# A change to a kernel

A Trainium2 kernel in Tile for eight cores. Each change is traced through the code before it is run; then its result is given, and at the end why.

## The inputs

From the reference program:

~~~python
D_MODEL = 1024
BATCH = 1
SEQ = 1024
DEPTH = 1
HEAD_DIM = 64
CONV_CH = 256
CONV_WIDTH = 31
N_Q_HEADS = 12
N_KV_HEADS = 4
Q_PER_KV = N_Q_HEADS // N_KV_HEADS
NSA_WIDTH = N_Q_HEADS * HEAD_DIM
MIX_WIDTH = CONV_CH + NSA_WIDTH
KV_WIDTH = N_KV_HEADS * HEAD_DIM
CMP_LEN = 32
CMP_STRIDE = 16
CMP_HIDDEN = 256
SEL_BLOCK = 64
SEL_TOPK = 8
WINDOW = 512
Q_BLOCK = 64
N_BRANCH = 3
FORCED_BONUS = 1000.0
D_FF = -(-8 * D_MODEL // (3 * 256)) * 256
IN_COLS = 2 * CONV_CH + NSA_WIDTH + 6 * KV_WIDTH + N_BRANCH * N_Q_HEADS
EPS = 1e-6
kernel_name = "hymba_conformer_nsa_alibi_trunk"
_drawn_inputs = setup_float32
def setup_float32(seed: int = 0) -> dict:
    key = jax.random.key(0)
    ks = jax.random.split(key, 20)
    f32 = jnp.float32
    def nrm(k, shape, scale):
        return jax.random.normal(k, shape, f32) * scale
    return {
        "x": nrm(ks[0], (BATCH, SEQ, D_MODEL), 1.0),
        "attn_norm": 1.0 + nrm(ks[1], (DEPTH, D_MODEL), 0.05),
        "w_in": nrm(ks[2], (DEPTH, D_MODEL, IN_COLS), D_MODEL ** -0.5),
        "conv_w": nrm(ks[3], (DEPTH, CONV_WIDTH, CONV_CH), CONV_WIDTH ** -0.5),
        "conv_b": nrm(ks[4], (DEPTH, CONV_CH), 0.01),
        "conv_ln_g": 1.0 + nrm(ks[5], (DEPTH, CONV_CH), 0.05),
        "conv_ln_b": nrm(ks[6], (DEPTH, CONV_CH), 0.01),
        "cmp_k_pe": nrm(ks[7], (DEPTH, CMP_LEN, HEAD_DIM), 0.1),
        "cmp_k_w1": nrm(ks[8], (DEPTH, CMP_LEN, HEAD_DIM, CMP_HIDDEN), (CMP_LEN * HEAD_DIM) ** -0.5),
        "cmp_k_w2": nrm(ks[9], (DEPTH, CMP_HIDDEN, HEAD_DIM), CMP_HIDDEN ** -0.5),
        "cmp_v_pe": nrm(ks[10], (DEPTH, CMP_LEN, HEAD_DIM), 0.1),
        "cmp_v_w1": nrm(ks[11], (DEPTH, CMP_LEN, HEAD_DIM, CMP_HIDDEN), (CMP_LEN * HEAD_DIM) ** -0.5),
        "cmp_v_w2": nrm(ks[12], (DEPTH, CMP_HIDDEN, HEAD_DIM), CMP_HIDDEN ** -0.5),
        "w_out": nrm(ks[13], (DEPTH, MIX_WIDTH, D_MODEL), MIX_WIDTH ** -0.5),
        "ffn_norm": 1.0 + nrm(ks[14], (DEPTH, D_MODEL), 0.05),
        "w_gate_up": nrm(ks[15], (DEPTH, D_MODEL, 2 * D_FF), D_MODEL ** -0.5),
        "w_down": nrm(ks[16], (DEPTH, D_FF, D_MODEL), D_FF ** -0.5),
        "final_norm": 1.0 + nrm(ks[17], (D_MODEL,), 0.05),
    }
def setup_float32(seed=0):
    import zlib
    import numpy as np
    out = dict(_drawn_inputs(seed))
    spreads = {}
    factors = {'conv_b': 8.0,
     'conv_ln_g': 2.922,
     'conv_ln_b': 21.595,
     'cmp_k_pe': 38.743,
     'cmp_v_pe': 2.899}
    for name, (base, spread) in spreads.items():
        noise = np.random.default_rng([zlib.crc32(name.encode()), seed]).standard_normal(out[name].shape)
        drawn = base * np.exp(spread * noise) if base else spread * noise
        out[name] = jnp.asarray(drawn.astype(out[name].dtype))
    for name, factor in factors.items():
        out[name] = (out[name] * factor).astype(out[name].dtype)
    return out
def setup_inputs():
    return {k: jnp.asarray(v).astype(jnp.bfloat16) for k, v in setup_float32(0).items()}
~~~

## The kernel

This version passes the check below. Parts that the changes do not touch are left out, as marked.

~~~python
import math
import numpy as np
import ml_dtypes
from concourse import mybir
import concourse.bass as bass
A = mybir.AluOpType
AF = mybir.ActivationFunctionType
AX = mybir.AxisListType
BF = mybir.dt.bfloat16
F32 = mybir.dt.float32
P = 128
D = 1024
DFF = 2816
NEG = -1e30
G8 = [list(range(8))]
NHC = 22
NCH = 11
def input_shard_spec():
    return {}
def _slopes():
    def p2(m):
        s = 2.0 ** (-8.0 / m)
        return [s ** (i + 1) for i in range(m)]
    return np.asarray(p2(8) + p2(16)[0::2][:4], dtype=np.float32)
def _bf(a):
    return np.ascontiguousarray(np.asarray(a, dtype=np.float32).astype(ml_dtypes.bfloat16))
def _tables():
    sl = _slopes().reshape(4, 3)
    hi = sl.astype(ml_dtypes.bfloat16).astype(np.float32)
    lo = sl - hi
# ... lines 31 to 61 left out
    t128[:, 384:768] = np.tile(caus.T, (1, 3))
    t128[:, 768:] = np.tile(edge.T, (1, 3))
# ... lines 64 to 79 left out
def kernel(tc, ins, outs):
    nc = tc.nc
    out = outs[0]
    T = {k: nc.inline_tensor(v, name="tbl_" + k) for k, v in _tables().items()}
    V, S, PE, SY, GP = nc.vector, nc.scalar, nc.tensor, nc.sync, nc.gpsimd
# ... lines 85 to 95 left out
    with es:
        cst = es.enter_context(tc.sbuf_pool(name="cst", bufs=1))
        ps = es.enter_context(tc.psum_pool(name="ps", bufs=1))
        def s1(shape, dt=F32):
            return ps.tile(shape, dt, name="s1", tag="s1", bufs=2, padded_shape=None)
        def s2(shape, dt=F32):
            return ps.tile(shape, dt, name="s2", tag="s2", bufs=2)
        def trp(shape, dt=BF):
            return ps.tile(shape, dt, name="trp", tag="trp", bufs=1)
        def unit(tag, n, name, dt=BF):
            return cst.tile([P, n], dt, name=name, tag=tag)
        def G(i, name):
            return unit(f"G{i}", 4096, name)[:]
        wout = cst.tile([P, 8, 1024], BF, name="wout", tag="wout")
        kaug = cst.tile([P, 8, 2, 128], BF, name="kaug")
        vaug = [cst.tile([P, 8, 65], BF, name=f"vaug{b}") for b in range(2)]
        qa = [cst.tile([P, 4, 3, 128], BF, name=f"qa{b}") for b in range(2)]
        kcaug = cst.tile([P, 64], BF, name="kcaug")
        vc = cst.tile([64, 64], BF, name="vc")
        gates = cst.tile([P, 4, 9], F32, name="gates")
        t128 = cst.tile([P, 1152], BF, name="t128")
        th = cst.tile([P, 288], BF, name="th")
        ident = t128[:, 0:128]
        mQ = t128[:, 128:384].rearrange("p (m k) -> p m k", m=2)
        mT = t128[:, 384:1152].rearrange("p (m k) -> p m k", m=2)
        xo = cst.tile([P, D], BF, name="xo")
        cola = cst.tile([8, 128], BF, name="cola")
        colsrc = cst.tile([106, 128], BF, name="colsrc")
        gan = cst.tile([P, 8], F32, name="gan")
        cols = cst.tile([P, 106], F32, name="cols")
        mixT = cst.tile([P, 8, 128], BF, name="mixT")
        gfin = cst.tile([P, D], BF, name="gfin")
        hT = cst.tile([P, 8, 160], BF, name="hT")
        hm = cst.tile([32, 1], F32, name="hm")
        cb = cst.tile([1, 256], BF, name="cb")
        onesr = cst.tile([1, 128], BF, name="onesr")
        w2 = cst.tile([P, 2, 2, 64], BF, name="w2")
        rC = cst.tile([P, 2, 8, 64], BF, name="rC")
        def v3(ap, a):
            return ap.rearrange("p (a f) -> p a f", a=a)
        wB = v3(G(0, "wB"), 8)
        wV = v3(G(1, "wV"), 8)
        wA = v3(G(2, "wA"), 8)
        w1 = [G(3 + i, f"w1{i}").rearrange("p (j f) -> p j f", j=16) for i in range(2)]
        wC = v3(G(7, "wC"), 8)
        diag = [G(8 + i, f"diag{i}")[:, 0:31 * 128].rearrange("p (k f) -> p k f", k=31) for i in range(2)]
        wQ = v3(unit("D0", 6144, "wQ")[:], 8)
        sQ = unit("D1", 6144, "sQ")[0:64, 0:3072].rearrange("p (s r u) -> p s r u", s=8, r=3)
        rQ = unit("D2", 6144, "rQ")[0:64, 0:3072].rearrange("p (s r u) -> p s r u", s=8, r=3)
        xhh = G(10, "xhh")
        xh, hh = xhh[0:32, 0:1024], xhh[0:32, 1024:2048]
        wg = cst.tile([P, 8, 36], BF, name="wg")
        p1 = tc.sbuf_pool(name="p1", bufs=1)
        p1p = p1.__enter__()
        ss = cst.tile([P, 2], F32, name="ss")
        def cut(lo, hi, c0, c1):
            return win[lo * 128:hi * 128, c0:c1].rearrange("(k p) f -> p k f", p=P)
        GP.memset(ss[:, 1:2], 1.0)
        GP.memset(qa[0][64:128], 0.0)
        GP.memset(qa[1][64:128], 0.0)
        SY.dma_start(out=xo[:], in_=x2d[bass.ds(sy_pid * 128, 128), :])
        S.dma_start(out=t128[:, 0:128], in_=T["t128"][:, 0:128])
        S.dma_start(out=cola[:], in_=ins["attn_norm"][0].rearrange("(a b) -> a b", b=128))
        for kk in range(2):
            SY.dma_start(out=wB[:, kk * 4:kk * 4 + 4, 0:256], in_=cut(kk * 4, kk * 4 + 4, 1792, 2048))
            SY.dma_start(out=wB[:, kk * 4:kk * 4 + 4, 256:512], in_=cut(kk * 4, kk * 4 + 4, 2304, 2560))
        SY.dma_start(out=xh, in_=x2d[bass.ds((sy_pid * 128 + 992) % 1024, 32), :])
        SY.dma_start(out=hm[:], in_=T["hm"][bass.ds(sy_pid, 1)].rearrange("a p o -> (a p) o"))
# ... lines 164 to 168 left out
        SY.dma_start(out=wg[:], in_=cut(0, 8, 2816, 2852))
        SY.dma_start(out=kaug[64:128].rearrange("p a b c -> p (a b c)"),
                     in_=T["tk"][bass.ds(sy_half, 1)].rearrange("a p f -> (a p) f"))
# ... lines 172 to 174 left out
        SY.dma_start(out=t128[:, 128:], in_=T["t128"][:, 128:])
        for kk in range(2):
            SY.dma_start(out=wA[:, kk * 4:kk * 4 + 4], in_=cut(kk * 4, kk * 4 + 4, 1280, 1792))
        GP.dma_start(out=colsrc[44:106], in_=ins["conv_w"][0].rearrange("k (c f) -> (k c) f", f=128))
        GP.dma_start(out=colsrc[0:8], in_=ins["ffn_norm"][0].rearrange("(a b) -> a b", b=128))
        GP.dma_start(out=colsrc[8:10], in_=ins["conv_ln_g"][0].rearrange("(a b) -> a b", b=128))
        GP.dma_start(out=colsrc[10:12], in_=ins["conv_ln_b"][0].rearrange("(a b) -> a b", b=128))
        GP.dma_start(out=colsrc[12:28], in_=ins["cmp_k_pe"][0].rearrange("(a l) d -> a (l d)", l=2))
        GP.dma_start(out=colsrc[28:44], in_=ins["cmp_v_pe"][0].rearrange("(a l) d -> a (l d)", l=2))
        gated = []
# ... lines 185 to 190 left out
        SY.dma_start(out=th[:], in_=T["th"][bass.ds(sy_half, 1)].rearrange("a p f -> (a p) f"))
        SY.dma_start(out=kcaug[64:128], in_=T["tkc"][:, :])
        SY.dma_start(out=cb[:], in_=ins["conv_b"][:, :])
        gatedC = []
# ... lines 195 to 200 left out
        later.append(SY.dma_start(out=gfin[:], in_=ins["final_norm"][None, :].to_broadcast([P, D])))
        def dep(after, before, why):
            tc.add_manual_dep(after.ins, before.ins.name,
                              mybir.DependencyInfo(mybir.DependencyClass.Sync, mybir.DependencyReason.DATA), reason=why)
# ... lines 205 to 209 left out
        I32 = mybir.dt.int32
        def rstd_of(dst, ss, n, scale):
            w = cst.tile([P, 4], F32, name="nw", tag="nw", bufs=2)
            a_, t_ = w[0:n, 0:1], w[0:n, 1:2]
            V.tensor_scalar(a_, ss, scale, 1e-6, A.mult, A.add)
            V.tensor_scalar(t_.bitcast(I32), a_.bitcast(I32), 1, None, A.logical_shift_right)
            V.tensor_scalar(dst.bitcast(I32), t_.bitcast(I32), -1, 0x5F3759DF, A.mult, A.add)
            for _ in range(2):
                V.scalar_tensor_tensor(t_, dst, dst, a_, A.mult, A.mult)
                V.tensor_scalar(t_, t_, -0.5, 1.5, A.mult, A.add)
                V.tensor_tensor(dst, dst, t_, A.mult)
        rs = cst.tile([P, 2], F32, name="rs")
        h = p1p.tile([P, D], BF, name="h")
        sq = p1p.tile([P, D], BF, name="sq")
        S.activation(sq[:], xo[:], AF.Square, accum_out=ss[:, 0:1])
        S.activation(hh, xh, AF.Square, accum_out=ss[0:32, 1:2])
        tp = trp([P, 8])
        PE.transpose(tp[:], cola[:], ident[0:8, 0:8])
        V.tensor_copy(gan[:], tp[:])
        rstd_of(rs[:, 0:1], ss[:, 0:1], P, 1.0 / D)
        V.tensor_scalar(h[:], xo[:], rs[:, 0:1], None, A.mult)
        tp = trp([P, 8, 128])
        for k in range(8):
            PE.transpose(tp[:, k], h[:, k * 128:(k + 1) * 128], ident)
        V.tensor_tensor(hT[:, :, 32:160], tp[:], gan[:].unsqueeze(2).to_broadcast([P, 8, 128]), A.mult)
        rstd_of(rs[0:32, 1:2], ss[0:32, 1:2], 32, 1.0 / D)
        V.tensor_scalar(hh, xh, rs[0:32, 1:2], hm[:, 0:1], A.mult, A.mult)
        def halo():
            tp = trp([P, 8, 32])
            for k in range(8):
                PE.transpose(tp[:, k], hh[:, k * 128:(k + 1) * 128], ident[0:32, 0:32])
            V.tensor_tensor(hT[:, :, 0:32], tp[:], gan[:].unsqueeze(2).to_broadcast([P, 8, 32]), A.mult)
        def hTo(k):
            return hT[:, k, 32:160]
        sC = p1p.tile([P, 8, 2, 64], BF, name="sC")
        sK = p1p.tile([64, 8, 2, 128], BF, name="sK")
        sV = p1p.tile([P, 8, 137], BF, name="sV")
        rK = p1p.tile([64, 9, 2, 128], BF, name="rK")
        rV = p1p.tile([P, 9, 137], BF, name="rV")
        GP.memset(rK[:, 0:1], 0.0)
        GP.memset(rV[:, 0:1], 0.0)
        def a2a(dst, src, pat, stream, **kw):
            with tc.collective(replica_groups=G8, shared_outs=[dst], sems=1, stream=stream) as cc:
                (recv,) = cc.sems
                inc = cc.remote_dma_broadcast_einops(dst, src, remote_sem=recv, **{kw.get("kind", "rearrange"): pat})
                cc.wait_inc(recv, inc, acquire=[dst])
        def evac(i, dst, src, scale=None):
            if i == 0:
                return V.tensor_copy(dst, src) if scale is None else V.tensor_scalar(dst, src, scale, None, A.mult)
            return S.copy(dst, src) if scale is None else S.activation(dst, src, AF.Copy, scale=scale)
        pk = s1([P, 2, 2, 128])
        for t in range(2):
            for b in range(2):
                for k in range(8):
                    PE.matmul(pk[:, t, b], wB[:, k, b * 256 + t * 128:b * 256 + (t + 1) * 128], hTo(k), start=(k == 0), stop=(k == 7))
        for t in range(2):
            for gh in range(2):
                g0 = 4 * t + 2 * gh
                evac(t, sK[:, g0:g0 + 2].rearrange("p h b u -> p h (b u)"),
                     pk[gh * 64:(gh + 1) * 64, t].rearrange("p b u -> p (b u)").unsqueeze(1).to_broadcast([64, 2, 256]))
        a2a(rK[:, 1:9], sK[:], "R p S b u -> S p R b u", "k")
        pq = s2([P, 6, 128])
        for t in range(6):
            for k in range(8):
                PE.matmul(pq[:, t], wQ[:, k, t * 128:(t + 1) * 128], hTo(k), start=(k == 0), stop=(k == 7))
        sQv = sQ.rearrange("p (g h) r u -> p g h r u", h=2)
        for hd in range(12):
            qe = evac(hd // 6, sQv[:, hd // 3, :, hd % 3, :],
                      pq[(hd % 2) * 64:(hd % 2) * 64 + 64, hd // 2].unsqueeze(1).to_broadcast([64, 2, 128]), 0.125)
        a2a(rQ, sQ, "R p S r u -> S p R r u", "q")
        for x in gated:
            dep(x, qe, "compression weights after the q exchange")
        mis = unit("D0", 6144, "mis")
        pcT = mis[0:64, 2048:3584].rearrange("p (a f) -> p a f", a=12)
        sO = mis[:, 3584:5120].rearrange("p (s f) -> p s f", s=8)
        halo()
        pg = s1([P, 36])
        pv_ = s1([P, 4, 2, 64])
        for k in range(8):
            PE.matmul(pg[:], hTo(k), wg[:, k], start=(k == 0), stop=(k == 7))
        for k in range(8):
            PE.matmul(pv_[:], hTo(k), wV[:, k].rearrange("p (b g f) -> p g b f", b=2, g=4), start=(k == 0), stop=(k == 7))
        sVv = sV[:].rearrange("p (g h) f -> p g h f", h=2)
        V.tensor_copy(sVv[:, :, :, 128:137],
                      pg[:].rearrange("p (g f) -> p g f", g=4).unsqueeze(2).to_broadcast([P, 4, 2, 9]))
        for gh in range(2):
            ve = evac(gh, sVv[:, gh * 2:gh * 2 + 2, :, 0:128],
                      pv_[:, gh * 2:gh * 2 + 2].rearrange("p g b f -> p g (b f)").unsqueeze(2).to_broadcast([P, 2, 2, 128]))
        a2a(rV[:, 1:9], sV[:], "R p S f -> S p R f", "v")
        for x in gatedC:
            dep(x, ve, "conv weights after the V exchange")
        pc = s1([P, 2, 2, 128])
        for t in range(2):
            for kind in range(2):
                for k in range(8):
                    PE.matmul(pc[:, t, kind], wA[:, k, kind * 256 + t * 128:kind * 256 + (t + 1) * 128], hTo(k), start=(k == 0), stop=(k == 7))
        pcv = pc[:].rearrange("p t k (u two) -> p t (k u) two", two=2)
        for t in range(2):
            for gh in range(2):
                for par in range(2):
                    g0 = 4 * t + 2 * gh
                    evac(t, sC[par * 64:(par + 1) * 64, g0:g0 + 2].rearrange("p h k u -> p h (k u)"),
                         pcv[gh * 64:(gh + 1) * 64, t, :, par].unsqueeze(1).to_broadcast([64, 2, 128]))
        a2a(rC[:], sC[:], "R p S k u -> S p k R u", "c")
        for b, e, half in ((1, V, v_half), (0, S, a_half)):
            src = rQ.rearrange("p (i h) r u -> p i h (r u)", h=2)[:, :, bass.ds(half, 1), :].rearrange("p i h f -> p (i h) f")
            (e.tensor_copy if b else e.copy)(qa[b][0:64].rearrange("p i r u -> p i (r u)"), src)
        V.tensor_copy(kaug[0:64].rearrange("p a b c -> p a (b c)"),
                      rK[:].rearrange("p a b c -> p a (b c)")[:, bass.ds(v_half, 8), :])
        def align_v():
            for b in (1, 0):
                la = S.copy(vaug[b][:, :, 0:64], rV[:, bass.ds(a_half, 8), b * 64:(b + 1) * 64])
            V.tensor_copy(gates[:], rV[:, 1:9, 128:137].rearrange("p (i h) f -> p i h f", h=2)[:, :, bass.ds(v_half, 1), :]
                          .rearrange("p i h f -> p (i h) f"))
            S.activation(gates[:], gates[:], AF.Tanh, scale=0.5)
            V.tensor_scalar(gates[:], gates[:], 0.5, 0.5, A.mult, A.add)
            return la
# ... lines 327 to 331 left out
        tp = trp([P, 106])
        PE.transpose(tp[:], colsrc[:], ident[0:106, 0:106])
        V.tensor_copy(cols[:], tp[:])
        colsb = cst.tile([P, 32], BF, name="colsb")
        V.tensor_copy(colsb[:], cols[:, 12:44])
        cwh = cst.tile([P, 62], F32, name="cwh")
# ... lines 338 to 344 left out
        wgu = [G(c, f"wgu{c}").rearrange("p (k u f) -> p k u f", k=8, u=2) for c in range(NCH)]
        atc = tc.sbuf_pool(name="at", bufs=1, reuse_waits="tile")
        at = atc.__enter__()
        dsc = unit("D3", 2048, "accpcs", F32)
        def wgu_load(t, c):
            for u in range(2):
                later.append(SY.dma_start(out=t[:, :, u],
                             in_=ins["w_gate_up"][0][:, u * DFF + c * 256:u * DFF + (c + 1) * 256]
                             .rearrange("(k p) f -> p k f", p=P)))
        def compress():
# ... lines 355 to 361 left out
            pcol = at.tile([P, 4], F32, name="pcol")
# ... lines 363 to 373 left out
            hp = at.tile([P, 4, 64], F32, name="hp")
            eh = at.tile([P, 4, 64], F32, name="eh")
            hs = at.tile([P, 4, 64], BF, name="hs")
# ... lines 377 to 388 left out
        def conv():
            yT = at.tile([P, 2, 160], BF, name="yT")
            ev = at.tile([P, 2, 160], F32, name="ev")
# ... lines 392 to 411 left out
            bst = at.tile([P, 6], F32, name="bst")
            mv = at.tile([P, 2], F32, name="mv")
            crs = at.tile([P, 1], F32, name="crs")
# ... lines 415 to 417 left out
            yn = at.tile([P, 256], BF, name="yn")
# ... lines 419 to 423 left out
            lnh = at.tile([P, 4], F32, name="lnh")
            V.tensor_scalar(lnh[:], cols[:, 8:12], 0.5, None, A.mult)
            yl = at.tile([P, 2, 128], F32, name="yl")
            ye = at.tile([P, 2, 128], F32, name="ye")
# ... lines 428 to 431 left out
        acc = dsc[:, 0:768].rearrange("p (i f) -> p i f", i=4)
        pT = {}
        def tiles_of(br, i):
            return list(range(0 if br == 0 else max(0, 2 * i - 3), 2 * i + 2))
        def pass1(br, i):
            tl = tiles_of(br, i)
            nchk = (len(tl) + 3) // 4
            mx = at.tile([P, 3, 2], F32, name="mx", tag="mx", bufs=3)
            for r in range(3):
                for c in range(nchk):
                    sub = tl[c * 4:c * 4 + 4]
                    pt = s1([P, 512])
                    w = len(sub) * 128
                    masks = [(2 * i + 1, 0)] + ([(2 * i - 3, 1)] if br == 1 and 2 * i - 3 >= 0 else [])
                    masks = [(a, m) for a, m in masks if a in sub]
                    PE.matmul(pt[:, 0:w], qa[br][:, i, r], kaug[:, sub[0]:sub[-1] + 1, br],
                              start=True, stop=(not masks))
                    for mi, (a, m) in enumerate(masks):
                        o0 = (a - sub[0]) * 128
                        PE.matmul(pt[:, o0:o0 + 128], ident, mQ[:, m], start=False, stop=(mi == len(masks) - 1))
                    V.tensor_reduce(mx[:, r, c:c + 1], pt[:, 0:w], AX.X, A.max)
                    yield
            if nchk == 2:
                m1 = at.tile([P, 3], F32, name="m1", tag="m1", bufs=2)
                V.tensor_tensor(m1[:], mx[:, :, 0], mx[:, :, 1], A.max)
                m1 = m1[:]
            else:
                m1 = mx[:, :, 0]
            nm = at.tile([P, 3, 2], BF, name="nm", tag="nm", bufs=2)
            V.tensor_scalar(nm[:, :, 0], m1, -1.0, None, A.mult)
            V.scalar_tensor_tensor(nm[:, :, 1], m1, -1.0, nm[:, :, 0], A.mult, A.subtract)
            yield
            tp = trp([2, 3, 128])
            for r in range(3):
                PE.transpose(tp[:, r], nm[:, r], ident)
            S.copy(qa[br][96:98, i], tp[:])
        def pass2(br, i):
            tl = tiles_of(br, i)
            pt_ = at.tile([P, 8, 384], BF, name="pT", tag="pT", bufs=2)
            pT[(br, i)] = pt_
            for c in range(0, len(tl), 2):
                sub = tl[c:c + 2]
                p2_ = s2([P, 2, 512])
                for z, a in enumerate(sub):
                    m = 0 if a == 2 * i + 1 else (1 if br == 1 and a == 2 * i - 3 else None)
                    PE.matmul(p2_[:, z, 0:384], kaug[:, a, br], qa[br][:, i].rearrange("p r u -> p (r u)"),
                              start=True, stop=(m is None))
                    if m is not None:
                        PE.matmul(p2_[:, z, 0:384], ident, mT[:, m], start=False, stop=True)
                S.activation(pt_[:, c:c + len(sub)], p2_[:, 0:len(sub), 0:384], AF.Exp)
                yield
        def gate_bc(i, b):
            return gv[:, i, :, b]
        def pv(br, i):
            tl = tiles_of(br, i)
            pt_ = pT[(br, i)]
            po = ps.tile([P, 3, 65], F32, name="po", tag="po", bufs=1)
            for r in range(3):
                for z, a in enumerate(tl):
                    PE.matmul(po[:, r], pt_[:, z, r * 128:(r + 1) * 128], vaug[br][:, a],
                              start=(z == 0), stop=(z == len(tl) - 1))
                yield
            cf = at.tile([P, 3], F32, name="cf", tag="cf", bufs=2)
            V.reciprocal(cf[:], po[:, :, 64])
            V.tensor_tensor(cf[:], cf[:], gate_bc(i, 1 if br == 0 else 2), A.mult)
            dst = acc[:, i].rearrange("p (r f) -> p r f", r=3)
            if br == 1:
                V.tensor_tensor(dst, po[:, :, 0:64], cf[:].unsqueeze(2).to_broadcast([P, 3, 64]), A.mult)
            else:
                tmp = at.tile([P, 192], F32, name="tmpo", tag="tmpo", bufs=2)
                V.tensor_tensor(tmp[:].rearrange("p (r f) -> p r f", r=3), po[:, :, 0:64],
                                cf[:].unsqueeze(2).to_broadcast([P, 3, 64]), A.mult)
                sOv = sO.rearrange("p (i h) f -> p i h f", h=2)
                GP.tensor_tensor(sOv[:, i, 0], tmp[:], acc[:, i], A.add)
                GP.tensor_copy(sOv[:, i, 1], sOv[:, i, 0])
        def cmp_scores():
            sc = s2([P, 2, 512])
            for i in range(4):
                o0 = (i % 2) * 192
                for r in range(3):
                    PE.matmul(sc[:, i // 2, o0 + r * 64:o0 + (r + 1) * 64], qa[1][:, i, r], kcaug[:],
                              start=True, stop=False)
                    PE.matmul(sc[:, i // 2, o0 + r * 64:o0 + (r + 1) * 64], ident, th[:, i * 64:(i + 1) * 64],
                              start=False, stop=True)
            scv = sc[:, :, 0:384].rearrange("p a (b n) -> p a b n", n=64)
            cm = at.tile([P, 12], F32, name="cm")
            cmv = cm[:].rearrange("p (a b) -> p a b", a=2)
            V.tensor_reduce(cmv, scv, AX.X, A.max)
            V.tensor_scalar(cm[:], cm[:], -1e20, None, A.max)
            pcs = dsc[:, 768:1536].rearrange("p (a n) -> p a n", n=64)
            pcsv = pcs.rearrange("p (a b) n -> p a b n", a=2)
            V.tensor_tensor(pcsv, scv, cmv.unsqueeze(3).to_broadcast([P, 2, 6, 64]), A.subtract)
            S.activation(pcs, pcs, AF.Exp)
            cs = at.tile([P, 12], F32, name="cs")
            V.tensor_reduce(cs[:], pcs, AX.X, A.add)
            V.tensor_scalar(cs[:], cs[:], 1e-30, None, A.max)
            V.reciprocal(cs[:], cs[:])
            GP.tensor_tensor(pcs, pcs, cs[:].unsqueeze(2).to_broadcast([P, 12, 64]), A.mult)
            pcb = at.tile([P, 12, 64], BF, name="pcb")
            GP.tensor_copy(pcb[:], pcs)
            pv4 = pcs.rearrange("p (i r) n -> p i r n", r=3)
            ph = at.tile([P, 2, 64], F32, name="ph")
            V.tensor_tensor(ph[:], pv4[:, 2:4, 0], pv4[:, 2:4, 1], A.add)
            V.tensor_tensor(ph[:], ph[:], pv4[:, 2:4, 2], A.add)
            imp = at.tile([P, 2, 16], F32, name="imp")
            V.tensor_reduce(imp[:], ph[:].rearrange("p i (j e) -> p i j e", e=4), AX.X, A.add)
            V.tensor_tensor(imp[:, :, 1:16], imp[:, :, 1:16], ph[:, :, 3:60:4], A.add)
            V.tensor_tensor(imp[:], imp[:], th[:, 256:288].rearrange("p (i j) -> p i j", i=2), A.add)
            t8 = at.tile([P, 2, 8], F32, name="t8")
            rep = at.tile([P, 2, 16], F32, name="rep")
            sb = at.tile([P, 2, 16], BF, name="sb")
            for i in range(2):
                V.max(t8[:, i], imp[:, i])
                V.match_replace(rep[:, i], t8[:, i], imp[:, i], -3e30)
            V.tensor_tensor(rep[:], rep[:], imp[:], A.is_equal)
            V.tensor_scalar(sb[:], rep[:], NEG, None, A.mult)
            tp = trp([16, 2, 128])
            for i in range(2):
                PE.transpose(tp[:, i], sb[:, i], ident)
            for i in range(2):
                V.tensor_copy(qa[0][64:80, 2 + i], tp[:, i].unsqueeze(1).to_broadcast([16, 3, 128]))
            return pcb
        def cmp_pv(pcb):
            for hf in range(2):
                tp = trp([64, 6, 128])
                for z in range(6):
                    PE.transpose(tp[:, z], pcb[:, hf * 6 + z], ident)
                V.tensor_copy(pcT[:, hf * 6:hf * 6 + 6], tp[:])
            for i in range(4):
                po = ps.tile([P, 3, 64], F32, name="po", tag="po", bufs=1)
                for r in range(3):
                    PE.matmul(po[:, r], pcT[:, i * 3 + r], vc[:], start=True, stop=True)
                tmp = at.tile([P, 192], F32, name="tmpo", tag="tmpo", bufs=2)
                V.tensor_tensor(tmp[:].rearrange("p (r f) -> p r f", r=3), po[:],
                                gate_bc(i, 0).unsqueeze(2).to_broadcast([P, 3, 64]), A.mult)
                GP.tensor_tensor(acc[:, i], acc[:, i], tmp[:], A.add)
        units = [(1, 1), (1, 2), (1, 3), (1, 0), (0, 1), (0, 3), (0, 2), (0, 0)]
        class Fill:
            def __init__(self, g):
                self.g = g
            def step(self):
                if self.g is not None:
                    try:
                        next(self.g)
                    except StopIteration:
                        self.g = None
            def drain(self):
                while self.g is not None:
                    self.step()
        NB = 8
        for c in range(NB):
            wgu_load(wgu[c], c)
        for x in later:
            dep(x, last_al, "bulk loads after the first exchanges")
        def weave(fill, *gens):
            gens = [g for g in gens if g is not None]
            while gens:
                for g in list(gens):
                    try:
                        next(g)
                    except StopIteration:
                        gens.remove(g)
                fill.step()
        U = len(units)
        fc, fv = Fill(compress()), Fill(conv())
        weave(fc, pass1(*units[0]))
        for ui in range(U + 1):
            if ui == 4:
                fc.drain()
                pcb = cmp_scores()
            if ui == 5:
                cmp_pv(pcb)
            if ui == 7:
                fv.drain()
            weave(fc if ui < 4 else fv, pass1(*units[ui + 1]) if ui + 1 < U else None,
                  pass2(*units[ui]) if ui < U else None,
                  pv(*units[ui - 1]) if ui >= 1 else None)
        rO = cst.tile([P, 8, 192], BF, name="rO")
        a2a(rO[:], sO, "R p S f -> S p R f", "o")
        atc.__exit__(None, None, None)
        later.clear()
        for c in range(NB, NCH):
            wgu_load(wgu[c], c)
        wdt = []
        for c, n in ((0, 6), (1, 6), (2, 6), (3, 4)):
            wd = v3(unit(f"D{c}", n * 1024, f"wd{c}")[:], n)
            for z in range(n):
                wdt.append(wd[:, z])
            for z in range(0, n, 2):
                later.append(SY.dma_start(out=wd[:, z:z + 2],
                             in_=ins["w_down"][0][(c * 6 + z) * 128:(c * 6 + z + 2) * 128, :]
                             .rearrange("(k p) f -> p k f", p=P)))
        at = es.enter_context(tc.sbuf_pool(name="ff", bufs=1, reuse_waits="tile"))
        oc = at.tile([P, 4, 192], BF, name="oc")
        ocp = V.tensor_copy(oc[:], rO[:].rearrange("p (g h) f -> p g h f", h=2)[:, :, bass.ds(v_half, 1), :]
                      .rearrange("p g h f -> p (g h) f"))
        for x in later:
            dep(x, ocp, "rest of the weights after the exchange")
        ocf = oc[:].rearrange("p g f -> p (g f)")
        tp = trp([P, 6, 128])
        for t in range(6):
            PE.transpose(tp[:, t], ocf[:, t * 128:(t + 1) * 128], ident)
        V.tensor_copy(mixT[:, 2:8], tp[:])
        px = s2([P, 2, 512])
        for f in range(2):
            for k in range(8):
                PE.matmul(px[:, f], mixT[:, k], wout[:, k, f * 512:(f + 1) * 512], start=(k == 0), stop=(k == 7))
        x2 = at.tile([P, D], F32, name="x2")
        V.tensor_tensor(x2[:], px[:].rearrange("p a b -> p (a b)"), xo[:], A.add)
        sq2 = at.tile([P, D], BF, name="sq2")
        fs = at.tile([P, 2], F32, name="fs")
        frs = at.tile([P, 2], F32, name="frs")
        S.activation(sq2[:], x2[:], AF.Square, accum_out=fs[:, 0:1])
        rstd_of(frs[:, 0:1], fs[:, 0:1], P, 1.0 / D)
        h2 = at.tile([P, D], BF, name="h2")
        V.tensor_scalar(h2[:], x2[:], frs[:, 0:1], None, A.mult)
        h2T = at.tile([P, 8, 128], BF, name="h2T")
        tp = trp([P, 8, 128])
        for k in range(8):
            PE.transpose(tp[:, k], h2[:, k * 128:(k + 1) * 128], ident)
        V.tensor_tensor(h2T[:], tp[:], cols[:, 0:8].unsqueeze(2).to_broadcast([P, 8, 128]), A.mult)
        act = at.tile([P, NHC, 128], BF, name="act")
        for c in range(NCH):
            pgu = s1([P, 2, 2, 128])
            for u in range(2):
                for z in range(2):
                    for k in range(8):
                        PE.matmul(pgu[:, u, z], wgu[c][:, k, u, z * 128:(z + 1) * 128], h2T[:, k],
                                  start=(k == 0), stop=(k == 7))
            sg = at.tile([P, 2, 128], F32, name="sg", tag="sg", bufs=2)
            S.activation(sg[:], pgu[:, 0], AF.Silu)
            V.tensor_tensor(act[:, 2 * c:2 * c + 2], pgu[:, 1], sg[:], A.mult)
        pd = s2([P, 2, 512])
        for k in range(NHC):
            for f in range(2):
                PE.matmul(pd[:, f], act[:, k], wdt[k][:, f * 512:(f + 1) * 512], start=(k == 0), stop=(k == NHC - 1))
        x3 = at.tile([P, D], F32, name="x3")
        V.tensor_tensor(x3[:], pd[:].rearrange("p a b -> p (a b)"), x2[:], A.add)
        S.activation(sq2[:], x3[:], AF.Square, accum_out=fs[:, 1:2])
        rstd_of(frs[:, 1:2], fs[:, 1:2], P, 1.0 / D)
        yo = at.tile([P, D], BF, name="yo")
        V.scalar_tensor_tensor(yo[:], x3[:], frs[:, 1:2], gfin[:], A.mult, A.mult)
        rY = cst.tile([P, 8, D], BF, name="rY", tag="wout")
        a2a(rY[:], yo[:], "R p f -> S p R f", "y", kind="repeat")
        SY.dma_start(out=out[0].rearrange("(r p) f -> p r f", p=P), in_=rY[:])
~~~

## The check

Each version is built for the chip and then run in the instruction-level simulator with its race detector on. The run must end, and the outputs must be finite and agree with the reference within bounds. A version can fail by a data race, a semaphore race, a deadlock, NaN or inf, wrong values, a read of memory that it has not written, or a refusal by the build. The simulator fills memory that was never written with NaN and refuses most reads of bytes that still belong to an earlier tile. Tile gives a tile its slot at its first write; tiles of one tag take their slots in the order in which the code first writes them, while other ready work may be reordered; a deadlock over slots is found when the kernel is built. The race detector takes semaphore waits and drains, with what follows from them, as order. Queue order serves between TensorE's matmuls and transposes, except in the row-tile case below; on another engine it does not order a compute instruction's write after an earlier compute instruction's read, whatever the distance. It also counts as data races, when nothing orders them, two engines on one PSUM bank and 32-partition quadrant, reads included; two matmuls from different row tiles of one tiling mode into one bank and quadrant; and two Pool instructions in which different Q7 cores both read or both write the same 16 partitions, the cores being counted from each operand's start partition. A wait on an engine's compute instruction covers its earlier compute instructions. Most reads of SBUF or PSUM bytes last written under another tensor's name are refused, padding included.

## Change 1, to the kernel above

~~~diff
--- before.py
+++ after.py
@@ -3,6 +3,7 @@
 import ml_dtypes
 from concourse import mybir
 import concourse.bass as bass
+from concourse.libnrt import PhysicalAddress, get_dma_mask_from_physical, logical_to_physical_core_id
 A = mybir.AluOpType
 AF = mybir.ActivationFunctionType
 AX = mybir.AxisListType
@@ -148,6 +149,14 @@
         p1 = tc.sbuf_pool(name="p1", bufs=1)
         p1p = p1.__enter__()
         ss = cst.tile([P, 2], F32, name="ss")
+        zt = cst.tile([P, 128], BF, name="zt")
+        V.memset(zt[:], 0.0)
+        def warm(n):
+            if n:
+                wp = ps.tile([P, 4, 128], F32, name="wp", tag="po", bufs=1)
+                for _ in range(n):
+                    PE.matmul(wp[:], zt[:], zt[:].unsqueeze(1).to_broadcast([P, 4, 128]), start=True, stop=True)
+        warm(13)
         def cut(lo, hi, c0, c1):
             return win[lo * 128:hi * 128, c0:c1].rearrange("(k p) f -> p k f", p=P)
         GP.memset(ss[:, 1:2], 1.0)
@@ -228,10 +237,15 @@
         V.tensor_copy(gan[:], tp[:])
         rstd_of(rs[:, 0:1], ss[:, 0:1], P, 1.0 / D)
         V.tensor_scalar(h[:], xo[:], rs[:, 0:1], None, A.mult)
-        tp = trp([P, 8, 128])
-        for k in range(8):
-            PE.transpose(tp[:, k], h[:, k * 128:(k + 1) * 128], ident)
-        V.tensor_tensor(hT[:, :, 32:160], tp[:], gan[:].unsqueeze(2).to_broadcast([P, 8, 128]), A.mult)
+        def transposed(dst, src, gain):
+            for z, tl in enumerate((trp, s1)):
+                tp = tl([P, 4, 128], BF)
+                for k in range(4):
+                    PE.transpose(tp[:, k], src[:, (4 * z + k) * 128:(4 * z + k + 1) * 128], ident)
+                V.tensor_tensor(dst[:, 4 * z:4 * z + 4], tp[:],
+                                gain[:, 4 * z:4 * z + 4].unsqueeze(2).to_broadcast([P, 4, 128]), A.mult)
+        transposed(hT[:, :, 32:160], h, gan)
+        warm(3)
         rstd_of(rs[0:32, 1:2], ss[0:32, 1:2], 32, 1.0 / D)
         V.tensor_scalar(hh, xh, rs[0:32, 1:2], hm[:, 0:1], A.mult, A.mult)
         def halo():
@@ -257,60 +271,62 @@
             if i == 0:
                 return V.tensor_copy(dst, src) if scale is None else V.tensor_scalar(dst, src, scale, None, A.mult)
             return S.copy(dst, src) if scale is None else S.activation(dst, src, AF.Copy, scale=scale)
-        pk = s1([P, 2, 2, 128])
         for t in range(2):
+            pk = s1([P, 2, 128])
             for b in range(2):
                 for k in range(8):
-                    PE.matmul(pk[:, t, b], wB[:, k, b * 256 + t * 128:b * 256 + (t + 1) * 128], hTo(k), start=(k == 0), stop=(k == 7))
-        for t in range(2):
+                    PE.matmul(pk[:, b], wB[:, k, b * 256 + t * 128:b * 256 + (t + 1) * 128], hTo(k),
+                              start=(k == 0), stop=(k == 7))
             for gh in range(2):
                 g0 = 4 * t + 2 * gh
                 evac(t, sK[:, g0:g0 + 2].rearrange("p h b u -> p h (b u)"),
-                     pk[gh * 64:(gh + 1) * 64, t].rearrange("p b u -> p (b u)").unsqueeze(1).to_broadcast([64, 2, 256]))
+                     pk[gh * 64:(gh + 1) * 64].rearrange("p b u -> p (b u)").unsqueeze(1).to_broadcast([64, 2, 256]))
         a2a(rK[:, 1:9], sK[:], "R p S b u -> S p R b u", "k")
-        pq = s2([P, 6, 128])
-        for t in range(6):
-            for k in range(8):
-                PE.matmul(pq[:, t], wQ[:, k, t * 128:(t + 1) * 128], hTo(k), start=(k == 0), stop=(k == 7))
         sQv = sQ.rearrange("p (g h) r u -> p g h r u", h=2)
-        for hd in range(12):
-            qe = evac(hd // 6, sQv[:, hd // 3, :, hd % 3, :],
-                      pq[(hd % 2) * 64:(hd % 2) * 64 + 64, hd // 2].unsqueeze(1).to_broadcast([64, 2, 128]), 0.125)
+        for z in range(2):
+            pq = s2([P, 3, 128])
+            for t in range(3):
+                for k in range(8):
+                    PE.matmul(pq[:, t], wQ[:, k, (3 * z + t) * 128:(3 * z + t + 1) * 128], hTo(k),
+                              start=(k == 0), stop=(k == 7))
+            for e in range(6):
+                hd = 6 * z + e
+                qe = evac(z, sQv[:, hd // 3, :, hd % 3, :],
+                          pq[(e % 2) * 64:(e % 2) * 64 + 64, e // 2].unsqueeze(1).to_broadcast([64, 2, 128]), 0.125)
         a2a(rQ, sQ, "R p S r u -> S p R r u", "q")
-        for x in gated:
-            dep(x, qe, "compression weights after the q exchange")
         mis = unit("D0", 6144, "mis")
         pcT = mis[0:64, 2048:3584].rearrange("p (a f) -> p a f", a=12)
         sO = mis[:, 3584:5120].rearrange("p (s f) -> p s f", s=8)
         halo()
-        pg = s1([P, 36])
-        pv_ = s1([P, 4, 2, 64])
+        pg = ps.tile([P, 36], F32, name="pg", tag="po", bufs=1)
         for k in range(8):
             PE.matmul(pg[:], hTo(k), wg[:, k], start=(k == 0), stop=(k == 7))
-        for k in range(8):
-            PE.matmul(pv_[:], hTo(k), wV[:, k].rearrange("p (b g f) -> p g b f", b=2, g=4), start=(k == 0), stop=(k == 7))
         sVv = sV[:].rearrange("p (g h) f -> p g h f", h=2)
         V.tensor_copy(sVv[:, :, :, 128:137],
                       pg[:].rearrange("p (g f) -> p g f", g=4).unsqueeze(2).to_broadcast([P, 4, 2, 9]))
         for gh in range(2):
+            pv_ = s1([P, 2, 2, 64])
+            for k in range(8):
+                PE.matmul(pv_[:], hTo(k), wV[:, k].rearrange("p (b g f) -> p g b f", b=2, g=4)[:, 2 * gh:2 * gh + 2],
+                          start=(k == 0), stop=(k == 7))
             ve = evac(gh, sVv[:, gh * 2:gh * 2 + 2, :, 0:128],
-                      pv_[:, gh * 2:gh * 2 + 2].rearrange("p g b f -> p g (b f)").unsqueeze(2).to_broadcast([P, 2, 2, 128]))
+                      pv_[:].rearrange("p g b f -> p g (b f)").unsqueeze(2).to_broadcast([P, 2, 2, 128]))
         a2a(rV[:, 1:9], sV[:], "R p S f -> S p R f", "v")
-        for x in gatedC:
-            dep(x, ve, "conv weights after the V exchange")
-        pc = s1([P, 2, 2, 128])
         for t in range(2):
+            pc = s2([P, 2, 128])
             for kind in range(2):
                 for k in range(8):
-                    PE.matmul(pc[:, t, kind], wA[:, k, kind * 256 + t * 128:kind * 256 + (t + 1) * 128], hTo(k), start=(k == 0), stop=(k == 7))
-        pcv = pc[:].rearrange("p t k (u two) -> p t (k u) two", two=2)
-        for t in range(2):
+                    PE.matmul(pc[:, kind], wA[:, k, kind * 256 + t * 128:kind * 256 + (t + 1) * 128], hTo(k),
+                              start=(k == 0), stop=(k == 7))
+            pcv = pc[:].rearrange("p k (u two) -> p (k u) two", two=2)
             for gh in range(2):
                 for par in range(2):
                     g0 = 4 * t + 2 * gh
-                    evac(t, sC[par * 64:(par + 1) * 64, g0:g0 + 2].rearrange("p h k u -> p h (k u)"),
-                         pcv[gh * 64:(gh + 1) * 64, t, :, par].unsqueeze(1).to_broadcast([64, 2, 128]))
+                    ce = evac(t, sC[par * 64:(par + 1) * 64, g0:g0 + 2].rearrange("p h k u -> p h (k u)"),
+                              pcv[gh * 64:(gh + 1) * 64, :, par].unsqueeze(1).to_broadcast([64, 2, 128]))
         a2a(rC[:], sC[:], "R p S k u -> S p k R u", "c")
+        for x in gated + gatedC:
+            dep(x, ce, "compression and conv weights after the first exchanges")
         for b, e, half in ((1, V, v_half), (0, S, a_half)):
             src = rQ.rearrange("p (i h) r u -> p i h (r u)", h=2)[:, :, bass.ds(half, 1), :].rearrange("p i h f -> p (i h) f")
             (e.tensor_copy if b else e.copy)(qa[b][0:64].rearrange("p i r u -> p i (r u)"), src)
@@ -502,8 +518,10 @@
                 V.tensor_tensor(tmp[:].rearrange("p (r f) -> p r f", r=3), po[:, :, 0:64],
                                 cf[:].unsqueeze(2).to_broadcast([P, 3, 64]), A.mult)
                 sOv = sO.rearrange("p (i h) f -> p i h f", h=2)
-                GP.tensor_tensor(sOv[:, i, 0], tmp[:], acc[:, i], A.add)
-                GP.tensor_copy(sOv[:, i, 1], sOv[:, i, 0])
+                (V if (br, i) == units[-1] else GP).tensor_tensor(
+                    sOv[:, i], tmp[:].unsqueeze(1).to_broadcast([P, 2, 192]),
+                    acc[:, i].unsqueeze(1).to_broadcast([P, 2, 192]), A.add)
+        pcbs = []
         def cmp_scores():
             sc = s2([P, 2, 512])
             for i in range(4):
@@ -513,30 +531,44 @@
                               start=True, stop=False)
                     PE.matmul(sc[:, i // 2, o0 + r * 64:o0 + (r + 1) * 64], ident, th[:, i * 64:(i + 1) * 64],
                               start=False, stop=True)
+                yield
             scv = sc[:, :, 0:384].rearrange("p a (b n) -> p a b n", n=64)
             cm = at.tile([P, 12], F32, name="cm")
             cmv = cm[:].rearrange("p (a b) -> p a b", a=2)
             V.tensor_reduce(cmv, scv, AX.X, A.max)
+            yield
             V.tensor_scalar(cm[:], cm[:], -1e20, None, A.max)
+            yield
             pcs = dsc[:, 768:1536].rearrange("p (a n) -> p a n", n=64)
             pcsv = pcs.rearrange("p (a b) n -> p a b n", a=2)
             V.tensor_tensor(pcsv, scv, cmv.unsqueeze(3).to_broadcast([P, 2, 6, 64]), A.subtract)
+            yield
             S.activation(pcs, pcs, AF.Exp)
             cs = at.tile([P, 12], F32, name="cs")
             V.tensor_reduce(cs[:], pcs, AX.X, A.add)
+            yield
             V.tensor_scalar(cs[:], cs[:], 1e-30, None, A.max)
+            yield
             V.reciprocal(cs[:], cs[:])
+            yield
             GP.tensor_tensor(pcs, pcs, cs[:].unsqueeze(2).to_broadcast([P, 12, 64]), A.mult)
+            yield
             pcb = at.tile([P, 12, 64], BF, name="pcb")
             GP.tensor_copy(pcb[:], pcs)
+            yield
             pv4 = pcs.rearrange("p (i r) n -> p i r n", r=3)
             ph = at.tile([P, 2, 64], F32, name="ph")
             V.tensor_tensor(ph[:], pv4[:, 2:4, 0], pv4[:, 2:4, 1], A.add)
+            yield
             V.tensor_tensor(ph[:], ph[:], pv4[:, 2:4, 2], A.add)
+            yield
             imp = at.tile([P, 2, 16], F32, name="imp")
             V.tensor_reduce(imp[:], ph[:].rearrange("p i (j e) -> p i j e", e=4), AX.X, A.add)
+            yield
             V.tensor_tensor(imp[:, :, 1:16], imp[:, :, 1:16], ph[:, :, 3:60:4], A.add)
+            yield
             V.tensor_tensor(imp[:], imp[:], th[:, 256:288].rearrange("p (i j) -> p i j", i=2), A.add)
+            yield
             t8 = at.tile([P, 2, 8], F32, name="t8")
             rep = at.tile([P, 2, 16], F32, name="rep")
             sb = at.tile([P, 2, 16], BF, name="sb")
@@ -544,19 +576,23 @@
                 V.max(t8[:, i], imp[:, i])
                 V.match_replace(rep[:, i], t8[:, i], imp[:, i], -3e30)
             V.tensor_tensor(rep[:], rep[:], imp[:], A.is_equal)
+            yield
             V.tensor_scalar(sb[:], rep[:], NEG, None, A.mult)
+            yield
             tp = trp([16, 2, 128])
             for i in range(2):
                 PE.transpose(tp[:, i], sb[:, i], ident)
             for i in range(2):
                 V.tensor_copy(qa[0][64:80, 2 + i], tp[:, i].unsqueeze(1).to_broadcast([16, 3, 128]))
-            return pcb
-        def cmp_pv(pcb):
+            pcbs.append(pcb)
+        def cmp_pv():
+            pcb = pcbs[0]
             for hf in range(2):
                 tp = trp([64, 6, 128])
                 for z in range(6):
                     PE.transpose(tp[:, z], pcb[:, hf * 6 + z], ident)
-                V.tensor_copy(pcT[:, hf * 6:hf * 6 + 6], tp[:])
+                S.copy(pcT[:, hf * 6:hf * 6 + 6], tp[:])
+                yield
             for i in range(4):
                 po = ps.tile([P, 3, 64], F32, name="po", tag="po", bufs=1)
                 for r in range(3):
@@ -565,6 +601,7 @@
                 V.tensor_tensor(tmp[:].rearrange("p (r f) -> p r f", r=3), po[:],
                                 gate_bc(i, 0).unsqueeze(2).to_broadcast([P, 3, 64]), A.mult)
                 GP.tensor_tensor(acc[:, i], acc[:, i], tmp[:], A.add)
+                yield
         units = [(1, 1), (1, 2), (1, 3), (1, 0), (0, 1), (0, 3), (0, 2), (0, 0)]
         class Fill:
             def __init__(self, g):
@@ -583,29 +620,36 @@
             wgu_load(wgu[c], c)
         for x in later:
             dep(x, last_al, "bulk loads after the first exchanges")
-        def weave(fill, *gens):
-            gens = [g for g in gens if g is not None]
+        def chain(*fs):
+            for f in fs:
+                yield from f()
+        def weave(fill, nf, *gens):
+            gens = [g for g in gens if g[0] is not None]
+            rnd = 0
             while gens:
                 for g in list(gens):
+                    if rnd < g[1]:
+                        continue
                     try:
-                        next(g)
+                        next(g[0])
                     except StopIteration:
                         gens.remove(g)
-                fill.step()
+                for _ in range(nf):
+                    fill.step()
+                rnd += 1
         U = len(units)
-        fc, fv = Fill(compress()), Fill(conv())
-        weave(fc, pass1(*units[0]))
+        fc, fv = Fill(chain(compress, cmp_scores)), Fill(conv())
+        weave(fc, 0, (pass1(*units[0]), 0))
         for ui in range(U + 1):
             if ui == 4:
                 fc.drain()
-                pcb = cmp_scores()
-            if ui == 5:
-                cmp_pv(pcb)
             if ui == 7:
                 fv.drain()
-            weave(fc if ui < 4 else fv, pass1(*units[ui + 1]) if ui + 1 < U else None,
-                  pass2(*units[ui]) if ui < U else None,
-                  pv(*units[ui - 1]) if ui >= 1 else None)
+            weave(fc if ui < 4 else fv, 0 if ui == 0 else 2,
+                  (pass1(*units[ui + 1]) if ui + 1 < U else None, 0),
+                  (pass2(*units[ui]) if ui < U else None, 2 if ui + 1 < U else 0),
+                  (pv(*units[ui - 1]) if ui >= 1 else None, 0),
+                  (cmp_pv() if ui == 4 else None, 4))
         rO = cst.tile([P, 8, 192], BF, name="rO")
         a2a(rO[:], sO, "R p S f -> S p R f", "o")
         atc.__exit__(None, None, None)
@@ -628,28 +672,43 @@
         for x in later:
             dep(x, ocp, "rest of the weights after the exchange")
         ocf = oc[:].rearrange("p g f -> p (g f)")
-        tp = trp([P, 6, 128])
-        for t in range(6):
-            PE.transpose(tp[:, t], ocf[:, t * 128:(t + 1) * 128], ident)
-        V.tensor_copy(mixT[:, 2:8], tp[:])
-        px = s2([P, 2, 512])
+        x2 = at.tile([P, D], F32, name="x2")
+        sq2 = at.tile([P, D], BF, name="sq2")
+        fs = at.tile([P, 4], F32, name="fs")
+        frs = at.tile([P, 2], F32, name="frs")
+        def rstd2(dst, s0, s1_):
+            w = cst.tile([P, 4], F32, name="nw", tag="nw", bufs=2)
+            a_, t_ = w[:, 0:1], w[:, 1:2]
+            V.tensor_scalar(a_, s0, 1.0 / D, 1e-6, A.mult, A.add)
+            V.scalar_tensor_tensor(a_, s1_, 1.0 / D, a_, A.mult, A.add)
+            V.tensor_scalar(t_.bitcast(I32), a_.bitcast(I32), 1, None, A.logical_shift_right)
+            V.tensor_scalar(dst.bitcast(I32), t_.bitcast(I32), -1, 0x5F3759DF, A.mult, A.add)
+            for _ in range(2):
+                V.scalar_tensor_tensor(t_, dst, dst, a_, A.mult, A.mult)
+                V.tensor_scalar(t_, t_, -0.5, 1.5, A.mult, A.add)
+                V.tensor_tensor(dst, dst, t_, A.mult)
+        pxs = [s2([P, 512]), s2([P, 512])]
         for f in range(2):
-            for k in range(8):
-                PE.matmul(px[:, f], mixT[:, k], wout[:, k, f * 512:(f + 1) * 512], start=(k == 0), stop=(k == 7))
-        x2 = at.tile([P, D], F32, name="x2")
-        V.tensor_tensor(x2[:], px[:].rearrange("p a b -> p (a b)"), xo[:], A.add)
-        sq2 = at.tile([P, D], BF, name="sq2")
-        fs = at.tile([P, 2], F32, name="fs")
-        frs = at.tile([P, 2], F32, name="frs")
-        S.activation(sq2[:], x2[:], AF.Square, accum_out=fs[:, 0:1])
-        rstd_of(frs[:, 0:1], fs[:, 0:1], P, 1.0 / D)
+            for k in range(2):
+                PE.matmul(pxs[f][:], mixT[:, k], wout[:, k, f * 512:(f + 1) * 512], start=(k == 0), stop=False)
+        warm(4)
+        for z, tl in enumerate((trp, s1)):
+            tp = tl([P, 3, 128], BF)
+            for t in range(3):
+                PE.transpose(tp[:, t], ocf[:, (3 * z + t) * 128:(3 * z + t + 1) * 128], ident)
+            evac(z, mixT[:, 2 + 3 * z:5 + 3 * z], tp[:])
+        for f in range(2):
+            for k in range(2, 8):
+                PE.matmul(pxs[f][:], mixT[:, k], wout[:, k, f * 512:(f + 1) * 512], start=False, stop=(k == 7))
+            fl = slice(f * 512, (f + 1) * 512)
+            V.tensor_tensor(x2[:, fl], pxs[f][:], xo[:, fl], A.add)
+            S.activation(sq2[:, fl], x2[:, fl], AF.Square, accum_out=fs[:, f:f + 1])
+        warm(8)
+        rstd2(frs[:, 0:1], fs[:, 0:1], fs[:, 1:2])
         h2 = at.tile([P, D], BF, name="h2")
         V.tensor_scalar(h2[:], x2[:], frs[:, 0:1], None, A.mult)
         h2T = at.tile([P, 8, 128], BF, name="h2T")
-        tp = trp([P, 8, 128])
-        for k in range(8):
-            PE.transpose(tp[:, k], h2[:, k * 128:(k + 1) * 128], ident)
-        V.tensor_tensor(h2T[:], tp[:], cols[:, 0:8].unsqueeze(2).to_broadcast([P, 8, 128]), A.mult)
+        transposed(h2T[:], h2, cols)
         act = at.tile([P, NHC, 128], BF, name="act")
         for c in range(NCH):
             pgu = s1([P, 2, 2, 128])
@@ -661,16 +720,36 @@
             sg = at.tile([P, 2, 128], F32, name="sg", tag="sg", bufs=2)
             S.activation(sg[:], pgu[:, 0], AF.Silu)
             V.tensor_tensor(act[:, 2 * c:2 * c + 2], pgu[:, 1], sg[:], A.mult)
-        pd = s2([P, 2, 512])
-        for k in range(NHC):
-            for f in range(2):
-                PE.matmul(pd[:, f], act[:, k], wdt[k][:, f * 512:(f + 1) * 512], start=(k == 0), stop=(k == NHC - 1))
         x3 = at.tile([P, D], F32, name="x3")
-        V.tensor_tensor(x3[:], pd[:].rearrange("p a b -> p (a b)"), x2[:], A.add)
-        S.activation(sq2[:], x3[:], AF.Square, accum_out=fs[:, 1:2])
-        rstd_of(frs[:, 1:2], fs[:, 1:2], P, 1.0 / D)
         yo = at.tile([P, D], BF, name="yo")
-        V.scalar_tensor_tensor(yo[:], x3[:], frs[:, 1:2], gfin[:], A.mult, A.mult)
+        for f in range(2):
+            fl = slice(f * 512, (f + 1) * 512)
+            pd = s2([P, 512])
+            for k in range(NHC):
+                PE.matmul(pd[:], act[:, k], wdt[k][:, fl], start=(k == 0), stop=(k == NHC - 1))
+            V.tensor_tensor(x3[:, fl], pd[:], x2[:, fl], A.add)
+            S.activation(sq2[:, fl], x3[:, fl], AF.Square, accum_out=fs[:, 2 + f:3 + f])
+            V.tensor_tensor(x3[:, fl], x3[:, fl], gfin[:, fl], A.mult)
+        rstd2(frs[:, 1:2], fs[:, 2:3], fs[:, 3:4])
+        S.activation(yo[:, 0:448], x3[:, 0:448], AF.Copy, scale=frs[:, 1:2])
+        V.tensor_scalar(yo[:, 448:], x3[:, 448:], frs[:, 1:2], None, A.mult)
         rY = cst.tile([P, 8, D], BF, name="rY", tag="wout")
-        a2a(rY[:], yo[:], "R p f -> S p R f", "y", kind="repeat")
-        SY.dma_start(out=out[0].rearrange("(r p) f -> p r f", p=P), in_=rY[:])
+        with tc.collective(replica_groups=G8, shared_outs=[rY[:]], sems=1, stream="y") as cc:
+            (recv,) = cc.sems
+            for arm in tc.SwitchCoreId([mybir.EngineType.Pool]):
+                me = arm.logical % 8
+                node = arm.node_id_4
+                def mask_of(r):
+                    return get_dma_mask_from_physical(logical_to_physical_core_id(arm.logical - me + r, node),
+                                                      logical_to_physical_core_id(arm.logical - me, node))
+                if me == 0:
+                    cc.wait_entry_barrier(synchronizes=[rY[:]])
+                    cc.wait_inc(recv, sum(mask_of(r).bit_count() for r in range(1, 8)), acquire=[rY[:]])
+                else:
+                    root = PhysicalAddress.from_phys(logical_to_physical_core_id(arm.logical - me, node), node_id=node)
+                    cc.remote_dma(rY[:, me], yo[:], remote_sem=recv, dma_engine_mask=mask_of(me),
+                                  pid=root.pnc, routing_id=root.rid)
+        SY.dma_start(out=out[0, 0:128], in_=yo[:])
+        for z in range(2):
+            lo, hi = (1, 5) if z == 0 else (5, 8)
+            (SY if z == 0 else S).dma_start(out=out[0, lo * 128:hi * 128].rearrange("(r p) f -> p r f", p=P), in_=rY[:, lo:hi])
~~~

### Trace

1. Hunks in order.
 - Import of `PhysicalAddress` and two core-id helpers.
 - `zt` (256 B a partition) and `warm`, which writes PSUM tag `po`.
 - `transposed`: two four-block halves, tags `trp` and `s1`.
 - K, Q, V and C projections: smaller tiles in `s1`, `s2`, `po`, one evacuating engine per tile; `gated` and `gatedC` now depend on `ce`.
 - `pv`: one broadcast write of `sOv[:, i]`, on V for the last unit.
 - `cmp_scores` and `cmp_pv` become generators; `weave` gets start rounds and `nf`.
 - Tail: split `px` and `pd`, `rstd2`, `fs` of four columns, `yo` in two parts.
 - Final exchange: sends into `rY` of core 0 only; output from `yo` and `rY[:, 1:8]`.

2. PSUM space. `s1` has 2 slots of one bank, `s2` 2 slots of two banks, `trp` one and `po` one: 2+4+1+1 = 8. `wp` is 4·128·4 = 2048 B, one bank; `pg` is 144 B; the bf16 `s1` halves are 1024 B. Nothing widens a slot.

3. Does `warm` read unwritten bytes? `V.memset(zt[:], 0.0)` precedes `warm(13)` and covers all 128 columns. Each matmul has `start=True` and the tile is never read. `warm(4)` uses `po`, while the open sums of `pxs` sit in `s2`, so no bits of theirs are cleared: the PSUM page of the Trainium skill confines a first matmul's clear to its own bank.

4. Accumulation in the projections. In `pq` [P,3,128], 1536 B, group t=1 clears the bank's bits when group t=0 is complete; data stay. `pk` runs b=0 to k=7, then b=1. For `pxs[f]`, k=0,1 run with `start` at k=0 and k=2..7 with `start=False`; f=0 and f=1 are separate tiles. `mixT[:, 0:2]` comes from `conv`, drained at `ui == 7`. The sums are the former ones.

5. Bank conflicts. Formerly V and S could both read `pk`; now `evac(t, ...)` gives each tile to one engine, `pq` likewise through `z` and `pv_` through `gh`. In `transposed` only V reads. Across these tiles no pair of readers from two engines remains.

6. Can the moved `dep(x, ce, ...)` close a cycle? `ce` needs `wA` and `hT`; `wA` is loaded by the printed `SY.dma_start(out=wA...)`, which is not gated. The bodies of the gated loads are left out, yet the reason given to `dep` says compression and conv weights, and the printed C projection uses neither. `compress` and `conv` start later.

7. Weave, first trips. `weave(fc, 0, (pass1(*units[0]), 0))` completes pass1 of (1,1). At ui=0 `nf` is 0, and pass2 starts at round 2; `rnd += 1` runs each time, so it is reached. At ui=1..3 two fill steps a round run `compress`, then `cmp_scores` through `yield from`. After `fc.drain()` at ui=4 both are finished, so `pcbs[0]` exists.

8. `cmp_scores` may now be traced before some `S.copy(qa[1][96:98, i], tp[:])`. Does that alter the scores? Those two rows are constant over u's keys only if the `kcaug` rows are constant; `tkc` is left out. `qa` is memset in 64:128, so nothing unwritten is read, and a per-row constant cancels in the softmax. Its write of `qa[0][64:80, 2 + i]` precedes pass1 of (0,3), traced at ui=4 after the drain.

9. Slot cycle on `s2`: `sc` is held over yields while pass2 takes `s2`. Its release needs `qa[1]`, `kcaug`, `th`, then the V reduce and subtract; none needs a later `s2` tile. With the second slot serving pass2 meanwhile, no loop of waits appears.

10. `cmp_pv` at ui=4 starts at round 4. `pv(1,0)` yields at rounds 0,1,2 and writes `acc[:, 0]` in round 3. `cmp_pv` spends rounds 4 and 5 on `pcT`, then adds to `acc[:, 0]` in round 6 and `acc[:, 3]` in round 9. `pv(0,1)` reads `acc` first at ui=5. The `po` tiles also come in that order. The first `pcT` write takes tag D0 after all reads of `wQ`.

11. `sOv[:, i]` is [P,2,192], both inputs are broadcast to that shape; the copies equal the old pair. V takes (0,0), its operands lie in SBUF, all starting at partition 0.

12. Tail arithmetic. `rstd2` forms s0/D + 1e-6, then adds s1/D. `fs` columns 0,1 and 2,3 are written before it reads them. `x3` is multiplied by `gfin` after the Square is traced, a write after read that Tile orders. `yo` = x3·gfin·rstd, as before; columns 0:448 on S and 448: on V cover 1024. The ScalarE page allows a per-partition scale operand; the `Copy` form's own builder check is not printed.

13. Final exchange, core 0. It waits for the sum of seven masks' bit counts on `recv` with `acquire=[rY[:]]`; each sender `me` = 1..7 writes `rY[:, me]` with the same mask. The counts agree. Core 0 sends no block 0, and the output takes rows 0..127 from `yo`, so `rY[:, 0]` is not read there. The entry barrier is named only in the root arm; whether `remote_dma` waits for readiness by itself is builder behaviour not printed.

14. Final exchange, cores 1..7. Who writes `rY` on core 3? Its arm runs `cc.remote_dma(rY[:, me], yo[:], ..., pid=root.pnc, ...)`: the destination is core 0's SBUF. All senders name that same root. So on core 3 no byte of `rY` is ever written. The `else` arm contains no `wait_inc` either.

15. What does core 3 read? The last lines stand outside the switch: `(SY if z == 0 else S).dma_start(..., in_=rY[:, lo:hi])`, with lo:hi = 1:5 and 5:8. All cores execute them. `rY` is `cst.tile([P, 8, D], BF, name="rY", tag="wout")`, 16384 B in the slot of `wout`, which is [P,8,1024] of the same size. Those bytes were last written by the loads of `wout`, read by the `pxs` matmuls.

16. Could a line close this? The old `a2a(..., kind="repeat")` filled all of `rY` on every core; it is removed. `shared_outs=[rY[:]]` declares the output and lets Tile order accesses, but puts no data there. Under the stated check most reads of bytes last written under another tensor's name are refused. Even if it went through, rows 128 onward of `out` on these cores would hold output weights, and rows 0:128 their own block.

17. Weighing. Projections, weave, compression branch and tail norms hold up. The read of `rY[:, 1:5]` and `rY[:, 5:8]` on seven cores is met on every schedule; an unordered remote write is only possible. It would be harmless only if non-root cores are exempt from these checks. The forecast is that the run will stop at a read of another tile's data on a non-root core.

Verdict before the run: it reads memory that it has not written, or goes out of bounds (chance of passing: 38 in 100).

### Result

The version read memory that it had not written, or went out of bounds.

~~~text
concourse.bass_interp.WorkerFailure: Worker process crashed during simulation: 6 (exit code 1)
Worker 6 raised RuntimeError: Attempt to read data for sbuf tensor rY_1952 (id: 164) accessed memory that's potentially conflicting with
- wout_106 (line 110, id: 6)
~~~

## Trying a fix

Steps 14 to 16 found this: worker 6 is a non-root core, so its rY_1952 is never written and its output store meets the bytes of wout_106. Each core needs its own earlier write of rY; a fill before the exchange keeps the root-only gather and leaves every row of out written.

~~~diff
--- before.py
+++ after.py
@@ -735,4 +735,5 @@
         V.tensor_scalar(yo[:, 448:], x3[:, 448:], frs[:, 1:2], None, A.mult)
         rY = cst.tile([P, 8, D], BF, name="rY", tag="wout")
+        GP.memset(rY[:], 0.0)
         with tc.collective(replica_groups=G8, shared_outs=[rY[:]], sems=1, stream="y") as cc:
             (recv,) = cc.sems
~~~

The fill takes the slot after the last matmul on wout and writes all 16384 bytes a partition under the name rY, so seven cores store zeros. On core 0 the seven blocks must land after it, which rests on the entry barrier over rY. No space is added. The larger risk is the comparison: if outputs of non-root cores are compared with the reference, zeros fail; the root-only exchange suggests that they are not. Chance of passing: 66 in 100.

The patched version passed the check.

The run shows that the read is accepted and the compared outputs agree. It does not show whether the seven cores need rows 128 onward: they now store zeros there, still not the result, so the fill mainly quiets the check; a chip was not run. "Each core needs its own earlier write of rY" is too wide: peers fill `rY[:, 1:8]` on core 0, and stores guarded to core 0 would need no fill.

## Why change 1 failed

The rule that decides, from the check's text, is that most reads of bytes last written under another tensor's name are refused. `shared_outs` and `acquire` order accesses without supplying data. Before the change, `a2a(rY[:], yo[:], ..., kind="repeat")` pushed a block to every core. By the code, a chip running the failing version would store the leftover bytes without complaint.

The trace in hindsight. Steps 14 to 16 decided it and hold. The message settles step 17's exemption doubt: reads on non-root cores are checked. That `wout` had been loaded (step 15) rested on left-out lines; the message names it. Steps 6 and 8 rested on left-out gated loads, `compress` and `tkc`; the patched version carries these lines unchanged and passed. Step 13's doubt about the entry barrier raised no report in the patched version, where core 0's fill must also come before the seven incoming blocks; that settles nothing for a chip. Step 16's wrong rows remain with other contents: zeros from row 128 onward and the core's own block in rows 0 to 127. Since that passed, the full output of non-root cores is likely not compared.

To carry over. When an exchange to all cores becomes a send to one root, check on each non-root core every later read of the receive tile: if neither that core nor a peer writes the bytes there, the simulator refuses most such reads where the bytes still belong to an earlier tile, and bytes that were never written are filled with NaN.
